# A change to a kernel

A Trainium2 kernel in raw Bass. Each change is traced through the code before it is run; then its result is given, and at the end why.

## The inputs

From the reference program:

~~~python
D_MODEL = 1024
BATCH = 1
SEQ = 1024
DEPTH = 1
CHUNK = 64
N_MIXERS = 4
EPS = 1e-6
D_FF = 2816
NEG_INF = -1e30
HGRN_HEADS = 8
HGRN_HEAD_DIM = D_MODEL // HGRN_HEADS
GLA_HEADS = 4
GLA_KEY_DIM = D_MODEL // 2
GLA_VALUE_DIM = D_MODEL
GLA_HEAD_K = GLA_KEY_DIM // GLA_HEADS
GLA_HEAD_V = GLA_VALUE_DIM // GLA_HEADS
GLA_GATE_RANK = 16
GLA_GATE_NORMALIZER = 16.0
ATTN_HEADS = 16
ATTN_HEAD_DIM = D_MODEL // ATTN_HEADS
LEFT_CHUNKS = 8
BAND = (LEFT_CHUNKS + 1) * CHUNK
REL_CLIP = 2 * CHUNK
N_REL = REL_CLIP + CHUNK
LRU_WIDTH = D_MODEL
LRU_HEADS = 4
LRU_BLOCK = LRU_WIDTH // LRU_HEADS
CONV_WIDTH = 4
LRU_C = 8.0
kernel_name = 'hybrid_chunk_causal_encoder'
_drawn_inputs = setup_inputs
def setup_inputs(seed: int = 0) -> dict:
    key = jax.random.key(seed)
    keys = iter(jax.random.split(key, 32))
    def normal(shape, scale):
        return scale * jax.random.normal(next(keys), shape, jnp.float32)
    n_a, n_b, n_c, n_d = [len(range(m, DEPTH, N_MIXERS)) for m in range(N_MIXERS)]
    d = D_MODEL
    a0 = jax.random.uniform(next(keys), (n_d, LRU_WIDTH), jnp.float32, minval=0.9, maxval=0.999)
    return {
        'x': normal((BATCH, SEQ, d), 1.0),
        'ffn_w_gate_up': normal((DEPTH, 2, d, 2 * D_FF), d ** -0.5),
        'ffn_w_down': normal((DEPTH, 2, D_FF, d), D_FF ** -0.5),
        'norm_gains': 1.0 + normal((DEPTH, 3, d), 0.02),
        'final_norm_gain': 1.0 + normal((d,), 0.02),
        'hgrn_w_in': normal((n_a, d, 4 * d), d ** -0.5),
        'hgrn_lower_bound_logits': normal((DEPTH + 1, d), 0.5),
        'hgrn_norm_gain': 1.0 + normal((n_a, HGRN_HEAD_DIM), 0.02),
        'hgrn_w_out': normal((n_a, d, d), d ** -0.5),
        'gla_w_in': normal((n_b, d, 2 * GLA_KEY_DIM + 2 * GLA_VALUE_DIM), d ** -0.5),
        'gla_w_gate_down': normal((n_b, d, GLA_GATE_RANK), d ** -0.5),
        'gla_w_gate_up': normal((n_b, GLA_GATE_RANK, GLA_KEY_DIM), GLA_GATE_RANK ** -0.5),
        'gla_gate_bias': normal((n_b, GLA_KEY_DIM), 0.1),
        'gla_norm_gain': 1.0 + normal((n_b, GLA_HEAD_V), 0.02),
        'gla_w_out': normal((n_b, GLA_VALUE_DIM, d), GLA_VALUE_DIM ** -0.5),
        'attn_w_qkv': normal((n_c, d, 3 * d), d ** -0.5),
        'attn_rel_bias': normal((n_c, ATTN_HEADS, N_REL), 0.1),
        'attn_w_out': normal((n_c, d, d), d ** -0.5),
        'lru_w_in': normal((n_d, d, 2 * LRU_WIDTH), d ** -0.5),
        'lru_conv_w': normal((n_d, CONV_WIDTH, LRU_WIDTH), CONV_WIDTH ** -0.5),
        'lru_conv_b': normal((n_d, LRU_WIDTH), 0.02),
        'lru_w_a': normal((n_d, LRU_HEADS, LRU_BLOCK, LRU_BLOCK), LRU_BLOCK ** -0.5),
        'lru_b_a': normal((n_d, LRU_WIDTH), 0.02),
        'lru_w_x': normal((n_d, LRU_HEADS, LRU_BLOCK, LRU_BLOCK), LRU_BLOCK ** -0.5),
        'lru_b_x': normal((n_d, LRU_WIDTH), 0.02),
        'lru_lambda': jnp.log(a0) - jnp.log1p(-a0),
        'lru_w_out': normal((n_d, LRU_WIDTH, d), LRU_WIDTH ** -0.5),
    }
def setup_inputs(seed=0):
    import zlib
    import numpy as np
    out = dict(_drawn_inputs(seed))
    spreads = {}
    factors = {'norm_gains': 3.004, 'final_norm_gain': 2.703, 'hgrn_norm_gain': 5.301}
    for name, (base, spread) in spreads.items():
        noise = np.random.default_rng([zlib.crc32(name.encode()), seed]).standard_normal(out[name].shape)
        drawn = base * np.exp(spread * noise) if base else spread * noise
        out[name] = __import__('jax').numpy.asarray(drawn.astype(out[name].dtype))
    for name, factor in factors.items():
        out[name] = (out[name] * factor).astype(out[name].dtype)
    return out
~~~

## The kernel

This version passes the check below. Parts that the changes do not touch are left out, as marked.

~~~python
from contextlib import ExitStack
import concourse.bass as bass
from concourse import mybir
F32 = mybir.dt.float32
F32R = mybir.dt.float32r
U32 = mybir.dt.uint32
ALU = mybir.AluOpType
ACT = mybir.ActivationFunctionType
P = 128
T = 1024
HALF = 512
LO, UP = slice(0, HALF), slice(HALF, T)
BOTH = (LO, UP)
D = 1024
DT = D // P
FF = 2816
FT = FF // P
GROUPS = FT // 2
HEADS = 8
NC = T // P
ROUNDS = (32, 8, 2)
NR = len(ROUNDS)
Q_LEN = tuple((3 - j) * P // 4 for j in range(3))
Q_OFF = tuple(sum(Q_LEN[:j]) for j in range(3))
QW = sum(Q_LEN)
Q_ALL = NC * QW
PW = 256
HALVES = 2 * (NR + 1)
SEL = 3 * 2 * NR + 4
OPS = NR + 2
MASKS = tuple((b, b) for b in ROUNDS) + ((1, 2),)
M_OFF = tuple(sum(P // step for _, step in MASKS[:n]) for n in range(len(MASKS) + 1))
HD = D // HEADS
QSCALE = float(HD) ** -0.5
EPS = 1e-6
V_NORM, V_FINAL, V_LOGIT0, V_LOGIT1, V_HEAD = 0, 3 * DT, 4 * DT, 5 * DT, 6 * DT
NVEC = V_HEAD + 1
L_MAX, L_E0, L_E1, L_SUM, L_INV, L_LB, L_ONE_MINUS, L_MINUS = range(8)
LN_EXP = "natural_log_exp_and_others"
TINY = 2.0 ** -60
def hgrn2_trunk(nc, x, w_gate_up, w_down, norm_gains, final_gain, w_in, lb_logits, head_gain,
                w_out, out):
    ctx = ExitStack()
    with ctx:
        def sb(stack, name, shape, dt=F32):
            return stack.enter_context(nc.sbuf_tensor(name, shape, dt))
        def sem(name):
            return ctx.enter_context(nc.semaphore(name))
        h_hi = sb(ctx, "h_hi", [P, DT, T], F32R)
        h_lo = sb(ctx, "h_lo", [P, DT, T], F32R)
        col_hi = sb(ctx, "col_hi", [P, 2, DT, P], F32R)
        col_lo = sb(ctx, "col_lo", [P, 2, DT, P], F32R)
# ... lines 53 to 57 left out
        gains = sb(ctx, "gains", [P, NVEC])
        lbv = sb(ctx, "lbv", [P, 8, HEADS])
        vec_rows = sb(ctx, "vec_rows", [NVEC, P])
        eps = sb(ctx, "eps", [P, 1])
        ffn_mem = ExitStack()
        xT = sb(ffn_mem, "xT", [P, DT, T])
# ... lines 64 to 74 left out
        mix_mem = ExitStack()
        og = sb(mix_mem, "og", [P, HEADS, T])
        sig_a = sb(mix_mem, "sig_a", [P, T])
        sig_q = sb(mix_mem, "sig_q", [P, T])
# ... lines 79 to 103 left out
        bank = [ctx.enter_context(nc.psum_tensor(f"bank{i}", [P, T], F32)) for i in range(4)]
        x_park = nc.dram_tensor("x_park", (P, DT * T), F32, kind="Internal").ap()
# ... lines 106 to 130 left out
            def __init__(self, tag):
                self.squared = sem(f"{tag}_squared")
                self.added = sem(f"{tag}_added")
                self.summed = sem(f"{tag}_summed")
                self.log = sem(f"{tag}_log")
                self.rstd = sem(f"{tag}_rstd")
                self.scaled = sem(f"{tag}_scaled")
                self.hi = sem(f"{tag}_hi")
                self.lo = [sem(f"{tag}_lo_even"), sem(f"{tag}_lo_odd")]
# ... lines 140 to 157 left out
        MIX0 = 4 * GROUPS
        OUT0 = MIX0 + 4 * HEADS
        FFN0 = OUT0 + DT
        rows_as_cols = [row[:].rearrange("p t (k c) -> p t k c", c=P) for row in (row_hi, row_lo)]
# ... lines 162 to 175 left out
        m_ops = sem("m_decayed_operands")
        m_lvl = sem("m_scores_done")
        m_sel = sem("m_scores_selected")
        m_vturn = sem("m_v_turned")
        m_vnat = sem("m_v_rows")
        m_kturn = sem("m_k_turned")
        m_knat = sem("m_k_rows")
        m_qexp = sem("m_exp_cum")
        m_qcum = sem("m_q_cum")
        m_upd = sem("m_state_products")
        m_state = sem("m_state_steps")
        m_o = sem("m_o_done")
        m_osq = sem("m_o_squared")
        m_osq_hi = sem("m_o_squared_hi")
        m_osq_lo = sem("m_o_squared_lo")
        m_osum = sem("m_o_summed")
        m_hlog = sem("m_head_log")
        m_hrstd = sem("m_head_rstd")
        m_norm = sem("m_o_normed")
        m_gated = sem("m_gated")
        m_zero = sem("m_buffers_zeroed")
        m_seen = sem("m_level_wait_passed")
        s_seen = sem("load_wait_passed")
        g_hi = sem("gated_hi_made")
        g_lo = sem("gated_lo_made")
        o_last = sem("mixer_last_units_first_half")
        o_add = sem("mixer_x_added")
        def addr(eng, value):
            return value if isinstance(value, int) else eng.snap(value)
        def load_col(eng, src, n, r, started=True, alone=False):
            if started:
                eng.wait_ge(s_clo, n - 3)
            if alone:
                eng.sem_inc(s_seen, 1)
            eng.dma_start(col_raw[:, r], src.rearrange("(k p) c -> p k c", p=P)).then_inc(s_cload[r], 16)
        def split_hi_col(eng, n, r, started=True, hi=col_hi, back=2):
            eng.wait_ge(s_cload[r], (n - r) * 4 + 16)
            if started:
                eng.wait_ge(s_cdone, n - back + 1)
            eng.activation(hi[:, r % 2], col_raw[:, r], ACT.Copy).then_inc(s_chi, 1)
        def split_lo_col(eng, n, r, hi=col_hi, lo=col_lo):
            eng.wait_ge(s_chi, n + 1)
            eng.tensor_tensor(lo[:, r % 2], col_raw[:, r], hi[:, r % 2].bitcast(F32),
                              ALU.subtract).then_inc(s_clo, 1)
        def pe_three(eng, dst, w_hi, w_lo, a_hi, a_lo, first, last, over=BOTH):
            for n, a in enumerate((a_hi, a_lo)):
                for s in over:
                    eng.matmul(dst[:, s], w_hi, a[:, s], start=first and n == 0, stop=False)
            for s in over:
                mm = eng.matmul(dst[:, s], w_lo, a_hi[:, s], start=False, stop=last)
            return mm
        def pe_col_tile(eng, r, k, dst, over=BOTH, split=(col_hi, col_lo)):
            return pe_three(eng, dst, split[0][:, r % 2, k], split[1][:, r % 2, k], h_hi[:, k], h_lo[:, k],
                            k == 0, k == DT - 1, over)
        def pe_col_unit(eng, n, r, dst, between=None):
            eng.wait_ge(s_clo, n + 1)
            for k in range(DT):
                mm = pe_col_tile(eng, r, k, dst)
                if k == DT - 1:
                    mm.then_inc(s_cdone, 1)
                if between:
                    between(k)
        def pe_first_units(eng, n, nm, split, sum_after=3):
            for c, s in enumerate(BOTH):
                for k in range(DT):
                    eng.wait_ge(nm.lo[k % 2], 4 * c + k // 2 + 1)
                    for u in range(2):
                        if c == 0 and k == 0:
                            eng.wait_ge(s_clo, n + u + 1)
                        mm = pe_col_tile(eng, u, k, bank[u], (s,), split)
                        if c == 1 and k == DT - 1:
                            mm.then_inc(s_cdone, 1)
                    if c == 0 and k == sum_after:
                        pe_norm_sum(eng, nm, 1, bank[2])
        sq_buf = (silu_g, prod)
        def act_square(eng, nm, c, d, ready=None, count=None):
            if ready is not None:
                eng.wait_ge(ready, count)
            q = DT * c + d
            if d >= 2:
                eng.wait_ge(nm.added, q - 1)
            eng.activation(sq_buf[d % 2][:, BOTH[c]], xT[:, d, BOTH[c]], ACT.Square).then_inc(nm.squared, 1)
        def dve_add_square(eng, nm, c, d):
            q = DT * c + d
            s = BOTH[c]
            eng.wait_ge(nm.squared, q + 1)
            if d:
                eng.wait_ge(nm.added, q)
                eng.tensor_tensor(sumsq[:, s], sumsq[:, s], sq_buf[d % 2][:, s], ALU.add).then_inc(nm.added, 1)
            else:
                eng.tensor_copy(sumsq[:, s], sq_buf[0][:, s]).then_inc(nm.added, 1)
        def pe_norm_sum(eng, nm, c, dst):
            eng.wait_ge(nm.added, DT * (c + 1))
            eng.matmul(dst[:, BOTH[c]], ones[:], sumsq[:, BOTH[c]], start=True, stop=True).then_inc(nm.summed, 1)
        def pe_square_sum(eng, nm, dst, tiles):
            for d in tiles:
                eng.wait_ge(nm.squared, d + 1)
                eng.matmul(dst[:, LO], ones[:], sq_buf[d % 2][:, LO],
                           start=d == 0, stop=d == DT - 1).then_inc(nm.added, 1)
        def act_rstd(eng, nm, c, src, ready=None):
            s = BOTH[c]
            eng.wait_ge(*(ready or (nm.summed, c + 1)))
            eng.activation(rstd[:, s], src[:, s], ACT.Ln, bias=eps[:], scale=1.0 / D).then_inc(nm.log, 1)
            eng.wait_ge(nm.log, c + 1)
            eng.activation(rstd[:, s], rstd[:, s], ACT.Exp, scale=-0.5).then_inc(nm.rstd, 1)
        def gain_col(which, d):
            v = V_NORM + which * DT + d
            return gains[:, v:v + 1]
        def dve_scale(eng, nm, which, c, d):
            s = BOTH[c]
            if d == 0:
                eng.wait_ge(nm.rstd, c + 1)
            if d >= 2:
                eng.wait_ge(nm.hi, DT * c + d - 1)
                eng.wait_ge(nm.lo[d % 2], 4 * c + d // 2)
            eng.scalar_tensor_tensor(out=sq_buf[d % 2][:, s], in0=xT[:, d, s], scalar=gain_col(which, d),
                                     in1=rstd[:, s], op0=ALU.mult, op1=ALU.mult).then_inc(nm.scaled, 1)
        def act_h_hi(eng, nm, c, d):
            eng.wait_ge(nm.scaled, DT * c + d + 1)
            eng.activation(h_hi[:, d, BOTH[c]], sq_buf[d % 2][:, BOTH[c]], ACT.Copy).then_inc(nm.hi, 1)
        def h_lo_part(eng, nm, c, d):
            s = BOTH[c]
            eng.wait_ge(nm.hi, DT * c + d + 1)
            eng.tensor_tensor(h_lo[:, d, s], sq_buf[d % 2][:, s], h_hi[:, d, s].bitcast(F32),
                              ALU.subtract).then_inc(nm.lo[d % 2], 1)
        def dve_h_tile(eng, nm, which, c, d):
            dve_scale(eng, nm, which, c, d)
            if d % 2:
                h_lo_part(eng, nm, c, d - 1)
        def act_early_slot(eng, slot, r):
            split_hi_col(eng, slot + r, r, slot > 0, back=4)
        def pool_norm(eng, nm, slot):
            for c in range(2):
                for d in range(1, DT, 2):
                    h_lo_part(eng, nm, c, d)
                split_lo_col(eng, slot + 2 + c, 2 + c)
        def sp_ffn(sp, f):
            wgu = w_gate_up[0, f.which]
            wd = w_down[0, f.which]
            def step(g, first=False):
                cols = [wgu[:, bass.ds(addr(sp, g * 2 * P + c0), P)] for c0 in (0, FF, P, FF + P)]
                rows = [wd[bass.ds(addr(sp, g * 2 * P + j * P), P), :] for j in range(2)]
                for j in range(4):
                    load_col(sp, cols[j], f.slot0 + 4 * g + j, j, not (first and f is ffn_a))
                for j in range(2):
                    if not first:
                        sp.wait_ge(f.rlo, 2 * g + j - 1)
                    elif f is ffn_b and j == 0:
                        sp.wait_ge(m_gated, HEADS)
                    sp.dma_start(row_raw[:, j], rows[j]).then_inc(f.rload[j], 16)
            step(0, True)
            with sp.Fori(1, GROUPS) as g:
                step(g)
        def pe_ffn(pe, f):
            def down(m):
                pe.wait_ge(f.rlo, 2 * m + 2)
                pe.wait_ge(f.alo, 2 * m + 2)
                for d in range(DT):
# ... lines 334 to 340 left out
                    elif d == 3:
                        pe.wait_ge(f.silu, 2 * m + 3)
                    else:
                        pe.wait_ge(f.xadd, DT * m + d - 3)
                    for t in range(2):
# ... lines 346 to 367 left out
            def step(g, last=False):
                n = f.slot0 + 4 * g
                pe.wait_ge(f.silu, 2 * g - 1)
                pe.wait_ge(f.prod, 2 * g - 1)
                pe_col_unit(pe, n, 0, bank[0])
                down(g - 1)
                for j in (1, 2, 3):
                    pe.wait_ge(f.xadd, DT * (g - 1) + 4 + j)
                    if not last or j < 3:
                        pe_col_unit(pe, n + j, j, bank[j])
                if last:
                    pe.wait_ge(s_clo, n + 4)
                    for c in range(2):
                        for k in range(DT):
                            mm = pe_col_tile(pe, 3, k, bank[3], (BOTH[c],))
                        mm.then_inc(s_cdone if c else f.last_up, 1)
            pe_first_units(pe, f.slot0, f.norm, rows_as_cols, DT - 1 if f is ffn_a else 4)
            for j in (2, 3):
                pe_col_unit(pe, f.slot0 + j, j, bank[j])
# ... lines 387 to 390 left out
        def act_ffn(act, f):
            def silu(g, t):
                act.wait_ge(s_cdone, f.slot0 + 4 * g + 2 * t + 1)
                if not (isinstance(g, int) and g == 0 and t == 0):
                    act.wait_ge(f.prod, 2 * g + t)
                act.activation(silu_g[:], bank[2 * t][:], ACT.Silu).then_inc(f.silu, 1)
            def hidden_hi(g, t):
                act.wait_ge(f.prod, 2 * g + t + 1)
                act.activation(act_hi[:, t], prod[:], ACT.Copy).then_inc(f.ahi, 1)
            def step(g, first=False, last=False):
                n = f.slot0 + 4 * g
                if not first:
                    split_hi_col(act, n + 1, 1)
                silu(g, 0)
                if not first:
                    split_hi_col(act, n + 2, 2)
                if first:
                    act.wait_ge(s_cdone, f.slot0 + 2)
                else:
                    act.wait_ge(f.down, DT * g)
                for t in range(2):
                    act.wait_ge(f.rload[t], 16 * g + 16)
                    act.activation(row_hi[:, t], row_raw[:, t], ACT.Copy).then_inc(f.rhi, 1)
                hidden_hi(g, 0)
                if not first:
                    split_hi_col(act, n + 3, 3)
                silu(g, 1)
                if not last:
                    split_hi_col(act, n + 4, 0)
                    hidden_hi(g, 1)
                else:
                    for c, s in enumerate(BOTH):
                        act.wait_ge(f.last_prod, c + 1)
                        act.activation(act_hi[:, 1, s], prod[:, s], ACT.Copy).then_inc(f.last_ahi, 1)
# ... lines 425 to 428 left out
        DVE_SCALES = (4, 5)
# ... lines 430 to 460 left out
        def pool_ffn(pool, f):
            def step(g, first=False, last=False):
                n = f.slot0 + 4 * g
                if not first:
                    split_lo_col(pool, n + 1, 1)
                    split_lo_col(pool, n + 2, 2)
                for t in range(2):
                    pool.wait_ge(f.rhi, 2 * g + t + 1)
                    pool.tensor_tensor(row_lo[:, t], row_raw[:, t], row_hi[:, t].bitcast(F32),
                                       ALU.subtract).then_inc(f.rlo, 1)
                if not first:
                    split_lo_col(pool, n + 3, 3)
                if not last:
                    split_lo_col(pool, n + 4, 0)
# ... lines 475 to 478 left out
        def dve_ffn(dve, f, scale):
            def down(m):
                for d in range(DT):
                    dve.wait_ge(f.down, DT * m + d + 1)
                    dve.scalar_tensor_tensor(out=xT[:, d], in0=bank[(1 + d) % 4][:], scalar=0.5,
                                             in1=xT[:, d], op0=ALU.mult, op1=ALU.add).then_inc(f.xadd, 1)
# ... lines 485 to 500 left out
            def step(g, first=False, last=False):
                if not first:
                    down(g - 1)
                for t in range(1 if last else 2):
                    if first and t == 0:
                        dve.wait_ge(f.norm.lo[1], DT)
                    else:
                        dve.wait_ge(f.alo, 2 * g + t)
                    dve.wait_ge(f.silu, 2 * g + t + 1)
                    dve.wait_ge(s_cdone, f.slot0 + 4 * g + 2 * t + 2)
                    dve.tensor_tensor(prod[:], silu_g[:], bank[2 * t + 1][:], ALU.mult).then_inc(f.prod, 1)
                    dve.wait_ge(f.ahi, 2 * g + t + 1)
                    dve.tensor_tensor(act_lo[:, t], prod[:], act_hi[:, t].bitcast(F32),
                                      ALU.subtract).then_inc(f.alo, 1)
            def last_hidden():
                dve.wait_ge(f.alo, 2 * GROUPS - 1)
                dve.wait_ge(f.silu, 2 * GROUPS)
                for c, s in enumerate(BOTH):
                    if c == 0:
                        dve.wait_ge(f.last_up, 1)
                    else:
                        dve.wait_ge(s_cdone, f.slot0 + 4 * GROUPS)
                    dve.tensor_tensor(prod[:, s], silu_g[:, s], bank[3][:, s], ALU.mult).then_inc(f.last_prod, 1)
                    dve.wait_ge(f.last_ahi, c + 1)
                    dve.tensor_tensor(act_lo[:, 1, s], prod[:, s], act_hi[:, 1, s].bitcast(F32),
                                      ALU.subtract).then_inc(f.last_alo, 1)
            step(0, True)
            with dve.Fori(1, GROUPS - 1) as g:
# ... lines 529 to 533 left out
        def round_bank(n):
            return {3: bank[0], 5: bank[0], 7: bank[3]}.get(n, small)
        def key_blocks(ap, b):
            return ap.rearrange("p (a j x) -> p a j x", j=4, x=b)[:, :, 0:3, :]
        def queries_after(ap, b, j):
            return ap.rearrange("p c (a y) -> p c a y", y=4 * b)[:, :, :, (j + 1) * b:4 * b]
        def by_tile(ap):
            return ap.rearrange("p (c t) -> p c t", t=P)
        def query_place(n, j):
            tiles = work[:, n % 2, T:T + Q_ALL].rearrange("p (c w) -> p c w", w=QW)
            return tiles[:, :, Q_OFF[j]:Q_OFF[j] + Q_LEN[j]].rearrange("p c (a y) -> p c a y", y=(3 - j) * ROUNDS[n])
        def sp_mixer(sp):
            def step(i):
                cols = [w_in[0][:, bass.ds(addr(sp, i * P + c0), P)] for c0 in (D, 0, 2 * D, 3 * D)]
                for j in range(4):
                    load_col(sp, cols[j], MIX0 + 4 * i + j, j, alone=True)
            step(0)
            sp.wait_ge(ffn_a.xadd, DT * (GROUPS + 1))
            sp.dma_start(x_park, xT[:].rearrange("p d t -> p (d t)")).then_inc(s_park, 16)
            with sp.Fori(1, HEADS) as i:
                step(i)
        def pe_mixer(pe):
            def updates(h):
                pe.wait_ge(m_knat, 2 * h + 2)
                pe.wait_ge(m_vnat, 2 * h + 2)
                pe.wait_ge(m_sel, SEL * (h + 1))
                for c in range(NC - 1):
                    mm = pe.matmul(small[:, c * P:(c + 1) * P], k_nat[:, c], v_nat[:, c],
                                   start=True, stop=True)
                mm.then_inc(m_upd, 1)
            def outputs(h):
                pe.wait_ge(m_qcum, h + 1)
                pe.wait_ge(m_state, 7 * h + 7)
                for c in range(NC):
                    s = slice(c * P, (c + 1) * P)
                    mm = pe.matmul(bank[3][:, s], v_nat[:, c], scores[:, s], start=True, stop=c == 0)
                    if c:
                        mm = pe.matmul(bank[3][:, s], state[:, c], q_cum[:, s], start=False, stop=True)
                mm.then_inc(m_o, 1)
            def head_sum(h):
                pe.wait_ge(m_osq_lo, h + 1)
                for s in BOTH:
                    pe.matmul(small[:, s], ones_r[:], osq_hi[:, s], start=True, stop=False)
                for s in BOTH:
                    mm = pe.matmul(small[:, s], ones_r[:], osq_lo[:, s], start=False, stop=True)
                mm.then_inc(m_osum, 1)
# ... lines 580 to 596 left out
            def turn_keys(h, half):
                if half == 0:
                    pe.wait_ge(m_ops, OPS * (h + 1))
                    pe.wait_ge(m_sel, SEL * h + 6 * NR + 2)
                turn(k_end, half, small[:, BOTH[half]], m_kturn)
            def last_round(i, half):
                n = 2 * NR + half
                if half == 0:
                    pe.wait_ge(m_ops, OPS * i + NR + 1)
                    pe.wait_ge(m_sel, SEL * i + 3 * (n - 1))
                else:
                    pe.wait_ge(m_vnat, 2 * i + 2)
                for c in range(4):
                    t = 4 * half + c
                    mm = pe.matmul(round_bank(n)[:, c * PW:c * PW + QW], k_t[:, t * P:(t + 1) * P],
                                   q_all[:, t], start=True, stop=True)
                mm.then_inc(m_lvl, 1)
            def turn(src, half, place, done):
                for c in range(4):
                    mm = pe.transpose(place[:, c * P:(c + 1) * P],
                                      src[:, half * HALF + c * P:half * HALF + (c + 1) * P], ident[:])
                mm.then_inc(done, 1)
            def step(i, first=False):
                n = MIX0 + 4 * i
                if first:
                    pe_first_units(pe, n, norms[1], mix_first)
                else:
                    pe.wait_ge(m_sel, SEL * (i - 1) + 6 * NR)
                    pe_col_unit(pe, n, 0, bank[0], between=lambda k: turn_keys(i - 1, k // 2) if k in (1, 3) else None)
                    updates(i - 1)
                    pe.wait_ge(m_og, i)
                    pe_col_unit(pe, n + 1, 1, bank[1])
                    outputs(i - 1)
                def in_v(k):
                    if k == 3:
                        head_sum(i - 1)
                    if k == 5:
                        score(i, 0)
                    if k == 7:
                        score(i, 1)
                def in_g(k):
                    if k % 2 and not first:
                        score(i, 2 + k // 2)
                    elif k in (3, 5, 7) and first:
                        score(i, (k - 3) // 2, k == 3)
                if first:
                    pe_col_unit(pe, n + 2, 2, bank[3])
                else:
                    pe.wait_ge(m_sigf, i + 1)
                    pe_col_unit(pe, n + 2, 2, bank[0], between=in_v)
                pe.wait_ge(m_q, i + 1)
                pe_col_unit(pe, n + 3, 3, bank[1], between=in_g)
                pe.wait_ge(m_vt, i + 1)
                if not first:
                    pe.wait_ge(m_norm, i)
                if first:
                    score(i, 3)
                turn(v_t, 0, bank[3][:, LO], m_vturn)
                turn(v_t, 1, bank[3][:, UP], m_vturn)
                if first:
                    score(i, 4)
                    score(i, 5)
                last_round(i, 0)
                last_round(i, 1)
            step(0, True)
            with pe.Fori(1, HEADS) as i:
                step(i)
            def out_tiles(u, heads):
                for k in heads:
                    if u == 0:
                        pe.wait_ge(g_lo, k + 1)
                    mm = pe_col_tile(pe, u, k, bank[u])
                if k == DT - 1:
                    mm.then_inc(s_cdone, 1)
            turn_keys(HEADS - 1, 0)
            turn_keys(HEADS - 1, 1)
            pe.wait_ge(s_clo, OUT0 + 1)
            pe.wait_ge(m_sel, SEL * (HEADS - 1) + 6 * NR)
            out_tiles(0, (0,))
            updates(HEADS - 1)
            out_tiles(0, (1, 2))
            outputs(HEADS - 1)
            out_tiles(0, range(3, 5))
            head_sum(HEADS - 1)
            out_tiles(0, range(5, DT - 1))
            pe.wait_ge(s_clo, OUT0 + 2)
            pe.wait_ge(m_og, HEADS)
            out_tiles(1, range(0, DT - 2))
            out_tiles(0, (DT - 1,))
            out_tiles(1, (DT - 2, DT - 1))
        def act_mixer(act):
            def exp(i, n):
                act.wait_ge(m_dif, OPS * i + n + 1)
                if n < NR:
                    keys = work[:, n % 2, 0:T].rearrange("p (a y) -> p a y", y=4 * ROUNDS[n])[:, :, 0:3 * ROUNDS[n]]
                    act.activation(keys, keys, ACT.Exp)
                    part = work[:, n % 2, T:T + Q_ALL]
                elif n == NR:
                    part = work[:, 1, T:T + HALF]
                else:
                    part = work[:, 1, 0:T]
                act.activation(part, part, ACT.Exp).then_inc(m_exp, 1)
            def o_square(h):
                act.wait_ge(m_o, h + 1)
                act.activation(logf[:], bank[3][:], ACT.Square).then_inc(m_osq, 1)
                act.wait_ge(m_osq, h + 1)
                act.activation(osq_hi[:], logf[:], ACT.Copy).then_inc(m_osq_hi, 1)
            def sigmoid_q(i):
                act.wait_ge(s_cdone, MIX0 + 4 * i + 2)
                act.activation(sig_q[:], bank[1][:], ACT.Sigmoid).then_inc(m_sigq, 1)
            def key_rows(h):
                for half in range(2):
                    act.wait_ge(m_kturn, 2 * h + half + 1)
                    act.activation(k_nat[:, 4 * half:4 * half + 4],
                                   small[:, BOTH[half]].rearrange("p (c v) -> p c v", v=P),
                                   ACT.Copy).then_inc(m_knat, 1)
            def head_rstd(h):
                act.wait_ge(m_osum, h + 1)
                act.activation(sig_q[:], small[:], ACT.Ln, bias=eps[:], scale=1.0 / HD).then_inc(m_hlog, 1)
                act.wait_ge(m_hlog, h + 1)
                act.activation(sig_q[:], sig_q[:], ACT.Exp, scale=-0.5).then_inc(m_hrstd, 1)
            def step(i, first=False):
                n = MIX0 + 4 * i
                if not first:
                    split_hi_col(act, n + 1, 1)
                    key_rows(i - 1)
                act.wait_ge(s_cdone, n + 1)
                if not first:
                    act.wait_ge(m_og, i)
                act.activation(sig_a[:], bank[0][:], ACT.Sigmoid).then_inc(m_sigf, 1)
                if first:
                    sigmoid_q(i)
                act.preload_act_table_set(LN_EXP)
                act.wait_ge(m_sigf, i + 1)
                act.activation(logf[:], sig_a[:], ACT.Ln, bias=lbv[:, L_LB, bass.ds(i, 1)],
                               scale=lbv[:, L_ONE_MINUS, bass.ds(i, 1)]).then_inc(m_logf, 1)
                if not first:
                    split_hi_col(act, n + 2, 2)
                act.wait_ge(m_cum, i + 1)
                if not first:
                    act.wait_ge(m_state, 7 * i)
                act.activation(tile_dec[:], cum[:, P - 1:T:P], ACT.Exp).then_inc(m_tdec, 1)
                if not first:
                    sigmoid_q(i)
                    act.preload_act_table_set(LN_EXP)
                exp(i, 0)
                if not first:
                    o_square(i - 1)
                exp(i, 1)
                if not first:
                    split_hi_col(act, n + 3, 3)
                act.activation(q_cum[:], cum[:], ACT.Exp).then_inc(m_qexp, 1)
                if not first:
                    act.wait_ge(m_q, i + 1)
                    head_rstd(i - 1)
                act.wait_ge(s_cdone, n + 3)
                act.activation(v_t[:], bank[3 if first else 0][:], ACT.Copy).then_inc(m_vt, 1)
                split_hi_col(act, n + 4, 0)
                for m in (2, 3, 4):
                    exp(i, m)
                act.wait_ge(s_cdone, n + 4)
                act.wait_ge(m_k, i + 1)
                act.activation(sig_a[:], bank[1][:], ACT.Sigmoid).then_inc(m_sigg, 1)
                for half in range(2):
                    act.wait_ge(m_vturn, 2 * i + half + 1)
                    act.activation(v_nat[:, 4 * half:4 * half + 4],
                                   bank[3][:, BOTH[half]].rearrange("p (c v) -> p c v", v=P),
                                   ACT.Copy).then_inc(m_vnat, 1)
            step(0, True)
            with act.Fori(1, HEADS) as i:
                step(i)
            act.wait_ge(s_cdone, OUT0)
            for h in range(HEADS - 1):
                if h == 0:
                    key_rows(HEADS - 1)
                if h == 2:
                    act.preload_act_table_set(LN_EXP)
                    split_hi_col(act, OUT0 + 1, 1)
                act.wait_ge(m_gated, h + 1)
                act.activation(h_hi[:, h], og[:, h], ACT.Copy).then_inc(g_hi, 1)
                if h == 4:
                    o_square(HEADS - 1)
            head_rstd(HEADS - 1)
            act.wait_ge(m_gated, HEADS)
            act.activation(h_hi[:, HEADS - 1], og[:, HEADS - 1], ACT.Copy).then_inc(g_hi, 1)
        def pool_mixer(pool):
            def exponents(i, n):
# ... lines 784 to 787 left out
                elif n == 2:
                    pool.wait_ge(m_lvl, HALVES * i + 2)
                else:
                    pool.wait_ge(m_lvl, HALVES * i + 4)
                if n == NR:
                    pairs = cum[:].rearrange("p (a two) -> p a two", two=2)
                    pool.tensor_tensor(work[:, 1, T:T + HALF].rearrange("p (a o) -> p a o", o=1),
                                       pairs[:, :, 1:2], pairs[:, :, 0:1], ALU.subtract).then_inc(m_dif, 1)
                    return
                if n > NR:
                    c3 = cum[:].rearrange("p (c t) -> p c t", t=P)
                    pool.tensor_tensor(work[:, 1, 0:T].rearrange("p (c t) -> p c t", t=P),
                                       c3[:, :, P - 1:P].broadcast_to([P, NC, P]), c3,
                                       ALU.subtract).then_inc(m_dif, 1)
                    return
                b = ROUNDS[n]
                c4 = key_blocks(cum[:], b)
                pool.tensor_tensor(key_blocks(work[:, n % 2, 0:T], b),
                                   c4[:, :, :, b - 1:b].broadcast_to([P, T // (4 * b), 3, b]), c4, ALU.subtract)
                for j in range(3):
                    after = queries_after(by_tile(cum[:]), b, j)
                    groups = cum[:].rearrange("p (c a y) -> p c a y", c=NC, y=4 * b)
                    ref = groups[:, :, :, (j + 1) * b - 1:(j + 1) * b]
                    op = pool.tensor_tensor(query_place(n, j), after,
                                            ref.broadcast_to([P, NC, P // (4 * b), (3 - j) * b]), ALU.subtract)
                op.then_inc(m_dif, 1)
            def step(i, first=False):
                n = MIX0 + 4 * i
                if not first:
                    split_lo_col(pool, n + 1, 1)
                    split_lo_col(pool, n + 2, 2)
                pool.wait_ge(m_cum, i + 1)
                exponents(i, 0)
                exponents(i, 1)
                if not first:
                    split_lo_col(pool, n + 3, 3)
                exponents(i, 2)
                split_lo_col(pool, n + 4, 0)
                exponents(i, 3)
                exponents(i, 4)
            step(0, True)
            with pool.Fori(1, HEADS) as i:
                step(i)
            split_lo_col(pool, OUT0 + 1, 1)
        def dve_mixer(dve):
            def state_chain(h):
                dve.wait_ge(m_upd, h + 1)
                dve.wait_ge(m_tdec, h + 1)
                dve.tensor_copy(state[:, 1], small[:, 0:P]).then_inc(m_state, 1)
                for c in range(1, NC - 1):
                    dve.wait_ge(m_state, 7 * h + c)
                    dve.scalar_tensor_tensor(out=state[:, c + 1], in0=state[:, c],
                                             scalar=tile_dec[:, c:c + 1],
                                             in1=small[:, c * P:(c + 1) * P],
                                             op0=ALU.mult, op1=ALU.add).then_inc(m_state, 1)
            def square_lo(h):
                dve.wait_ge(m_osq_hi, h + 1)
                dve.tensor_tensor(osq_lo[:], logf[:], osq_hi[:].bitcast(F32), ALU.subtract).then_inc(m_osq_lo, 1)
            def gate(h):
                dve.wait_ge(m_hrstd, h + 1)
                dve.scalar_tensor_tensor(out=sig_q[:], in0=bank[3][:],
                                         scalar=gains[:, V_HEAD:V_HEAD + 1], in1=sig_q[:],
                                         op0=ALU.mult, op1=ALU.mult).then_inc(m_norm, 1)
                dve.wait_ge(m_og, h + 1)
                dve.wait_ge(m_norm, h + 1)
                dve.tensor_tensor(og[:, bass.ds(h, 1)], og[:, bass.ds(h, 1)],
                                  sig_q[:].rearrange("p (o t) -> p o t", o=1),
                                  ALU.mult).then_inc(m_gated, 1)
            def operands(i, n):
# ... lines 857 to 873 left out
            def select(i, n):
                r, half = n // 2, n % 2
                tokens = scores[:, half * HALF:(half + 1) * HALF]
                done = 3 * n - max(n - 2 * NR, 0)
                for j in range(3 if r < NR else 2):
                    if not (isinstance(i, int) and i == 0 and done + j == 0):
                        dve.wait_ge(m_sel, SEL * i + done + j)
                    if j == 0:
                        dve.wait_ge(m_lvl, HALVES * i + n + 1)
# ... lines 883 to 892 left out
                    elif j == 0:
                        place = by_tile(tokens)
                        mask = ident[:].bitcast(U32).rearrange("p (o t) -> p o t", o=1).broadcast_to([P, 4, P])
                        src = tiles[:, :, 0:P]
                    else:
                        place = tokens.rearrange("p (c a two) -> p c a two", c=4, two=2)[:, :, :, 1:2]
                        mask = masks[:, M_OFF[NR]:M_OFF[NR + 1]].bitcast(U32).rearrange(
# ... lines 900 to 902 left out
            def step(i, first=False):
                n = MIX0 + 4 * i
                if not first:
                    dve.wait_ge(m_kturn, 2 * i)
                dve.wait_ge(m_sigf, i + 1)
                dve.tensor_scalar(k_t[:], sig_a[:], lbv[:, L_MINUS, bass.ds(i, 1)],
                                  lbv[:, L_ONE_MINUS, bass.ds(i, 1)], ALU.mult, ALU.add).then_inc(m_k, 1)
                if not first:
                    state_chain(i - 1)
                dve.wait_ge(m_logf, i + 1)
                for c in range(NC):
                    s = slice(c * P, (c + 1) * P)
                    cs = dve.tensor_tensor_scan(cum[:, s], ones[:], logf[:, s], 0.0, ALU.mult, ALU.add)
                cs.then_inc(m_cum, 1)
                dve.wait_ge(m_sigq, i + 1)
                dve.scalar_tensor_tensor(out=q_all[:, :, 0:P], in0=by_tile(sig_q[:]), scalar=QSCALE, in1=by_tile(bank[1][:]),
                                         op0=ALU.mult, op1=ALU.mult).then_inc(m_q, 1)
                dve.wait_ge(m_q, i + 1)
                if not first:
                    square_lo(i - 1)
                operands(i, 0)
                if first:
                    select(i, 0)
                    operands(i, 1)
                else:
                    operands(i, 1)
                    select(i, 0)
                select(i, 1)
                if not first:
                    gate(i - 1)
                select(i, 2)
                operands(i, 2)
                select(i, 3)
                operands(i, 3)
                select(i, 4)
                operands(i, 4)
                select(i, 5)
                for m in (6, 7):
                    select(i, m)
                dve.wait_ge(m_qexp, i + 1)
                dve.tensor_tensor(by_tile(q_cum[:]), by_tile(q_cum[:]), q_all[:, :, 0:P], ALU.mult).then_inc(m_qcum, 1)
                dve.wait_ge(m_sigg, i + 1)
                if first:
                    dve.wait_ge(s_park, 16)
                dve.tensor_tensor(og[:, bass.ds(i, 1)], sig_a[:].rearrange("p (o t) -> p o t", o=1),
                                  bank[1][:].rearrange("p (o t) -> p o t", o=1),
                                  ALU.mult).then_inc(m_og, 1)
            for done in norms[1].lo:
                dve.wait_ge(done, DT)
            dve.memset(scores[:], 0.0).then_inc(m_zero, 1)
            dve.memset(work[:, :, 0:T], 0.0).then_inc(m_zero, 1)
            dve.wait_ge(m_zero, 2)
            step(0, True)
            with dve.Fori(1, HEADS) as i:
                step(i)
            def gated_lo(h):
                dve.wait_ge(g_hi, h + 1)
                dve.tensor_tensor(h_lo[:, h], og[:, h], h_hi[:, h].bitcast(F32),
                                  ALU.subtract).then_inc(g_lo, 1)
            for h in range(4):
                gated_lo(h)
            state_chain(HEADS - 1)
            gated_lo(4)
            square_lo(HEADS - 1)
            for h in range(5, HEADS - 1):
                gated_lo(h)
            gate(HEADS - 1)
            gated_lo(HEADS - 1)
        def act_out(act, nm):
            for d in range(DT - 2):
                split_hi_col(act, OUT0 + d + 2, (d + 2) % 4)
                act_square(act, nm, 0, d, o_add, d + 1)
            act_square(act, nm, 0, 6, o_add, 7)
            act_square(act, nm, 0, 7, o_add, 8)
            for d in range(DT - 2):
                act_square(act, nm, 1, d)
            for n in (FFN0, FFN0 + 1):
                split_hi_col(act, n, n % 4, False, rows_as_cols[0])
            act_rstd(act, nm, 0, bank[1])
            for d in range(4):
                act_h_hi(act, nm, 0, d)
            act_square(act, nm, 1, 6, o_add, 9)
            for d in (4, 5):
                act_h_hi(act, nm, 0, d)
            act_square(act, nm, 1, 7, o_add, 10)
            for d in (6, 7):
                act_h_hi(act, nm, 0, d)
            act_early_slot(act, FFN0, 2)
            act_rstd(act, nm, 1, bank[2])
            for d in range(DT):
                act_h_hi(act, nm, 1, d)
            act_early_slot(act, FFN0, 3)
        def dve_out(dve, nm, which):
            def x_add(d, s):
                dve.tensor_tensor(xT[:, d, s], xT[:, d, s], bank[d % 4][:, s], ALU.add).then_inc(o_add, 1)
# ... lines 998 to 1021 left out
        def act_gain(eng, c, d):
            s = BOTH[c]
            eng.activation(xT[:, d, s], xT[:, d, s], ACT.Copy,
                           scale=gains[:, V_FINAL + d:V_FINAL + d + 1]).then_inc(s_gained, 1)
        def pool_final(eng):
            done = 0
            for c in range(2):
                for d in range(DVE_SCALES[c], DT):
                    done += 1
                    eng.wait_ge(norms[3].rstd, c + 1)
                    eng.wait_ge(s_gained, done)
                    eng.tensor_tensor(xT[:, d, BOTH[c]], xT[:, d, BOTH[c]], rstd[:, BOTH[c]],
                                      ALU.mult).then_inc(s_final[1], 1)
        DVE_PLACES = (4, 6)
        ACT_PLACES = (0, 1, 2, 3, 5, 7)
        def wait_placed(eng, t):
            who = 0 if t in DVE_PLACES else 1
            eng.wait_ge(s_placed_out[who], (DVE_PLACES, ACT_PLACES)[who].index(t) + 1)
        @block.sync
        def _(sp):
            for t in range(NC):
                if t == 4:
                    sp.dma_start(vec_rows[V_NORM:V_FINAL], norm_gains[0].rearrange("w (a p) -> (w a) p", p=P)).then_inc(s_vec, 16)
                    sp.dma_start(vec_rows[V_FINAL:V_LOGIT0], final_gain.rearrange("(a p) -> a p", p=P)).then_inc(s_vec, 16)
                    sp.dma_start(vec_rows[V_LOGIT0:V_HEAD], lb_logits.rearrange("w (a p) -> (w a) p", p=P)).then_inc(s_vec, 16)
                    sp.dma_start(vec_rows[V_HEAD:NVEC], head_gain).then_inc(s_vec, 16)
                if t >= 4:
                    sp.wait_ge(s_turned, t - 3)
                sp.dma_start(stage[:, t % 4], x[0, t * P:(t + 1) * P, :]).then_inc(s_xload[t % 4], 16)
            sp_ffn(sp, ffn_a)
            sp_mixer(sp)
            sp.wait_ge(s_park, 16)
            for d in range(4):
                load_col(sp, w_out[0][:, d * P:(d + 1) * P], OUT0 + d, d)
            for d in range(DT):
                sp.wait_ge(g_lo, d + 1)
                sp.dma_start(xT[:, d], x_park[:, d * T:(d + 1) * T]).then_inc(s_back[d], 16)
            for d in range(4, DT):
                load_col(sp, w_out[0][:, d * P:(d + 1) * P], OUT0 + d, d % 4)
            sp_ffn(sp, ffn_b)
            for t in range(NC):
                wait_placed(sp, t)
                sp.dma_start(out[0, t * P:(t + 1) * P, :], stage[:, t % 4]).then_inc(s_out[t % 4], 16)
            for done in s_out:
                sp.wait_ge(done, 16 * NC // 4)
        @block.gpsimd
        def _(pool):
            pool.memset(ones[:], 1.0).then_inc(s_ones, 1)
            pool.memset(eps[:], EPS).then_inc(s_eps, 1)
            pool.memset(ident[:], 0.0).then_inc(s_ident, 1)
            pool.memset(masks[:], 1.0).then_inc(s_mask, 1)
            pool.wait_ge(s_ident, 1)
            pool.affine_select(out=ident[:], in_=ident[:], compare_op=ALU.not_equal, fill=1.0, base=0,
                               pattern=[[-1, P]], channel_multiplier=1).then_inc(s_ident, 1)
            for n, (b, step) in enumerate(MASKS):
                m = masks[:, M_OFF[n]:M_OFF[n + 1]]
                pool.wait_ge(s_mask, 2 * n + 1)
                pool.affine_select(out=m, in_=m, compare_op=ALU.is_ge, fill=0.0, base=0,
                                   pattern=[[-step, P // step]], channel_multiplier=1).then_inc(s_mask, 1)
                pool.wait_ge(s_mask, 2 * n + 2)
# ... lines 1082 to 1103 left out
            def place(t):
                act.wait_ge(s_turned, t + 1)
                act.activation(xT[:, :, t * P:(t + 1) * P], bank[1][:].rearrange("p (d t) -> p d t", t=P),
                               ACT.Copy).then_inc(s_placed[1], 1)
# ... lines 1108 to 1145 left out
        def _(dve):
            def place(t):
                dve.wait_ge(s_turned, t + 1)
                dve.tensor_copy(xT[:, :, t * P:(t + 1) * P],
                                bank[0][:].rearrange("p (d t) -> p d t", t=P)).then_inc(s_placed[0], 1)
# ... lines 1151 to 1157 left out
            dve.wait_ge(s_lb, 1)
            dve.tensor_tensor(lbv[:, L_E0], l0, lbv[:, L_MAX], ALU.subtract).then_inc(s_lb, 1)
            dve.tensor_tensor(lbv[:, L_E1], l1, lbv[:, L_MAX], ALU.subtract).then_inc(s_lb, 1)
            place(4)
            place(6)
# ... lines 1163 to 1169 left out
            dve.tensor_scalar(lbv[:, L_ONE_MINUS], lbv[:, L_LB], -1.0, 1.0, ALU.mult, ALU.add).then_inc(s_lb, 1)
            dve.tensor_scalar(lbv[:, L_MINUS], lbv[:, L_LB], 1.0, None, ALU.subtract).then_inc(s_lb, 1)
            dve.wait_ge(s_lb, 8)
            dve.tensor_scalar(lbv[:, L_LB], lbv[:, L_LB], TINY, None, ALU.max).then_inc(s_lb, 1)
# ... lines 1174 to 1187 left out
            def scale_turn(c, d):
                if c == 0 and d in (2, 3):
                    return
                if c == 0 and d in (4, 5):
                    d -= 2
                if d == 0:
                    dve.wait_ge(norms[3].rstd, c + 1)
                if d < DVE_SCALES[c]:
                    dve.scalar_tensor_tensor(out=xT[:, d, BOTH[c]], in0=xT[:, d, BOTH[c]],
                                             scalar=gains[:, V_FINAL + d:V_FINAL + d + 1],
                                             in1=rstd[:, BOTH[c]], op0=ALU.mult,
                                             op1=ALU.mult).then_inc(s_final[0], 1)
# ... lines 1200 to 1205 left out
        def _(pe):
# ... lines 1207 to 1234 left out
            for c in range(2):
                for d in (DT - 2, DT - 1):
# ... lines 1237 to 1239 left out
                    for k in range(DT):
                        mm = pe_col_tile(pe, d, k, bank[d % 4], (BOTH[c],))
                        if k == DT - 1:
                            mm.then_inc(o_last if c == 0 else s_cdone, 1)
                        if c == 1 and d == DT - 2 and k == 3:
                            pe_norm_sum(pe, norms[2], 0, bank[1])
            pe_ffn(pe, ffn_b)
            pe_norm_sum(pe, norms[3], 1, bank[2])
            for t in range(NC):
                if t >= 2:
                    wait_placed(pe, t - 2)
                for d in range(DT):
                    if t % 4 == 0:
                        by_dve = DVE_SCALES[t // 4]
                        if d < by_dve:
                            pe.wait_ge(s_final[0], (t // 4) * DVE_SCALES[0] + d + 1)
                        else:
                            pe.wait_ge(s_final[1], (t // 4) * (DT - DVE_SCALES[0]) + d - by_dve + 1)
                    mm = pe.transpose(bank[t % 2][:, d * P:(d + 1) * P], xT[:, d, t * P:(t + 1) * P],
                                      ident[:])
                mm.then_inc(s_outturn, 1)
_INS = ['x', 'ffn_w_gate_up', 'ffn_w_down', 'norm_gains', 'final_norm_gain', 'hgrn_w_in',
        'hgrn_lower_bound_logits', 'hgrn_norm_gain', 'hgrn_w_out']
def kernel(**inputs):
# ... lines 1264 to 1268 left out
    for name in _INS:
        a = np.ascontiguousarray(inputs[name])
        arrays[f"in_{name}"] = a
        args.append(nc.dram_tensor(f"in_{name}", a.shape, mybir.dt.from_np(a.dtype), kind="ExternalInput").ap())
    args.append(nc.dram_tensor("trunk_out", (1, T, D), F32, kind="ExternalOutput").ap())
# ... lines 1274 to 1277 left out
~~~

## The check

Each version is built for the chip and then run in the instruction-level simulator with its race detector on. The run must end, and the outputs must be finite and agree with the reference within bounds. A version can fail by a data race, a semaphore race, a deadlock, NaN or inf, wrong values, a read of memory that it has not written, or a refusal by the build. The simulator fills memory that was never written with NaN and refuses most reads of bytes that still belong to an earlier tile. The race detector takes semaphore waits and drains, with what follows from them, as order. Queue order serves between TensorE's matmuls and transposes, except in the row-tile case below; on another engine it does not order a compute instruction's write after an earlier compute instruction's read, whatever the distance. It also counts as data races, when nothing orders them, two engines on one PSUM bank and 32-partition quadrant, reads included; two matmuls from different row tiles of one tiling mode into one bank and quadrant; and two Pool instructions in which different Q7 cores both read or both write the same 16 partitions, the cores being counted from each operand's start partition. A wait on an engine's compute instruction covers its earlier compute instructions. Most reads of SBUF or PSUM bytes last written under another tensor's name are refused, padding included.

## Change 1, to the kernel above

~~~diff
--- before.py
+++ after.py
@@ -197,6 +197,7 @@
         m_seen = sem("m_level_wait_passed")
         s_seen = sem("load_wait_passed")
         g_hi = sem("gated_hi_made")
+        g_lo_first = sem("gated_lo_made_of_head_0")
         g_lo = sem("gated_lo_made")
         o_last = sem("mixer_last_units_first_half")
         o_add = sem("mixer_x_added")
@@ -664,7 +665,7 @@
             def out_tiles(u, heads):
                 for k in heads:
                     if u == 0:
-                        pe.wait_ge(g_lo, k + 1)
+                        wait_gated(pe, k)
                     mm = pe_col_tile(pe, u, k, bank[u])
                 if k == DT - 1:
                     mm.then_inc(s_cdone, 1)
@@ -828,7 +829,16 @@
             step(0, True)
             with pool.Fori(1, HEADS) as i:
                 step(i)
+            gated_lo(pool, 0, g_lo_first)
             split_lo_col(pool, OUT0 + 1, 1)
+        def wait_gated(eng, h):
+            if h == 0:
+                eng.wait_ge(g_lo_first, 1)
+            else:
+                eng.wait_ge(g_lo, h)
+        def gated_lo(eng, h, done):
+            eng.wait_ge(g_hi, h + 1)
+            eng.tensor_tensor(h_lo[:, h], og[:, h], h_hi[:, h].bitcast(F32), ALU.subtract).then_inc(done, 1)
         def dve_mixer(dve):
             def state_chain(h):
                 dve.wait_ge(m_upd, h + 1)
@@ -955,19 +965,15 @@
             step(0, True)
             with dve.Fori(1, HEADS) as i:
                 step(i)
-            def gated_lo(h):
-                dve.wait_ge(g_hi, h + 1)
-                dve.tensor_tensor(h_lo[:, h], og[:, h], h_hi[:, h].bitcast(F32),
-                                  ALU.subtract).then_inc(g_lo, 1)
-            for h in range(4):
-                gated_lo(h)
+            for h in range(1, 4):
+                gated_lo(dve, h, g_lo)
             state_chain(HEADS - 1)
-            gated_lo(4)
+            gated_lo(dve, 4, g_lo)
             square_lo(HEADS - 1)
             for h in range(5, HEADS - 1):
-                gated_lo(h)
+                gated_lo(dve, h, g_lo)
             gate(HEADS - 1)
-            gated_lo(HEADS - 1)
+            gated_lo(dve, HEADS - 1, g_lo)
         def act_out(act, nm):
             for d in range(DT - 2):
                 split_hi_col(act, OUT0 + d + 2, (d + 2) % 4)
@@ -1054,7 +1060,7 @@
             for d in range(4):
                 load_col(sp, w_out[0][:, d * P:(d + 1) * P], OUT0 + d, d)
             for d in range(DT):
-                sp.wait_ge(g_lo, d + 1)
+                wait_gated(sp, d)
                 sp.dma_start(xT[:, d], x_park[:, d * T:(d + 1) * T]).then_inc(s_back[d], 16)
             for d in range(4, DT):
                 load_col(sp, w_out[0][:, d * P:(d + 1) * P], OUT0 + d, d % 4)
~~~

### Trace

1. Hunks in order.
 - A new semaphore `g_lo_first` is declared.
 - `out_tiles` (PE) replaces `pe.wait_ge(g_lo, k + 1)` with `wait_gated(pe, k)`.
 - The Pool mixer gains `gated_lo(pool, 0, g_lo_first)` before `split_lo_col(pool, OUT0 + 1, 1)`. It reads `og[:, 0]` and `h_hi[:, 0]` and writes `h_lo[:, 0]`.
 - `wait_gated` and `gated_lo` become functions of the trunk.
 - The DVE tail loses head 0 and increments `g_lo` for heads 1 to 7 only.
 - The SP reload of `xT[:, d]` waits through `wait_gated(sp, d)`.

2. Names. `gated_lo` and `wait_gated` are defined at the indent of `pool_mixer` and `dve_mixer`. `pe_mixer` and `pool_mixer` are written earlier but call them only when the engine blocks run, so late binding resolves them. The old local `gated_lo` in `dve_mixer` is removed, so nothing printed there shadows the new one, and its three-argument calls match. The semaphore's name string is new among those printed. The printed semaphores stand under the 256 on the core, of which some are reserved.

3. Counts on `g_lo`. DVE increments it for h = 1, 2, 3, then 4, then 5, 6, then 7, so after head h the value is h. `wait_gated` for h = 1 asks for 1, for h = 4 asks for 4, for h = 7 asks for 7. Each value is met exactly when that head is done. `g_lo_first` gets one increment from Pool and is waited at 1. Each semaphore has one incrementing engine and is never cleared in the printed lines, so no two different increments can satisfy one wait.

4. Would a wait elsewhere still want `g_lo` at 8? The printed waits are the two altered ones. Parts of `dve_out` and of the PE, Pool and ACT blocks are left out; nothing is assumed of them.

5. Is the new Pool instruction legal? It is a `tensor_tensor` subtract with operands `og[:, 0]` (F32, 128 by 1024), `h_hi[:, 0].bitcast(F32)`, and output `h_lo[:, 0]` (F32R). `h_lo_part` runs on Pool in `pool_norm` with the same kind of operands and this same output tensor. All operands are in SBUF, so the bar on GpSimd touching PSUM is not met. All three start at partition 0, so each Q7 core stays in its own 16 partitions.

6. Is `og[:, 0]` final, and `h_hi[:, 0]` written, when Pool reads them? Pool waits `g_hi >= 1`. ACT gives that on `act.activation(h_hi[:, h], og[:, h], ACT.Copy)` for h = 0, after `act.wait_ge(m_gated, 1)`. `m_gated` comes from the DVE instruction that last writes `og[:, 0]`. Thus DVE write, ACT read and write, and Pool read form a chain of waits. Both reads are under the names that wrote the bytes.

7. Does Pool overwrite `h_lo[:, 0]` while PE still uses it for the mixer projections? ACT runs `act.wait_ge(s_cdone, OUT0)` before the loop that raises `g_hi`. `s_cdone` at OUT0 means the last mixer column unit has finished; units complete on one TensorE queue. Pool's wait on `g_hi` inherits that, so the write follows every such matmul.

8. Does PE still see both parts of head 0? `out_tiles(0, (0,))` runs `g_lo_first >= 1`, whose Pool instruction comes after `g_hi >= 1`. So `h_hi[:, 0]` and `h_lo[:, 0]` are both covered. For k = 1 the wait is `g_lo >= 1`, whose DVE increment followed `g_hi >= 2`; for k = 7, `g_lo >= 7` followed `g_hi >= 8`. `out_tiles(1, range(0, 6))` has no wait of its own, but PE has already waited for heads 0 to 6 in its order. The last call uses heads 6 and 7 after `out_tiles(0, (7,))`.

9. The old wait for k = 0 also covered all earlier DVE work of step 7. Does PE now write a bank that DVE reads? `bank[0]` is read by selects 3 and 5. PE waits `m_sel >= SEL * 7 + 18`, and six selects of three give 18, so select 5 is finished. ACT's copy of `bank[0]` to `v_t` is behind `m_vt`, waited before the turns in step 7. `updates(7)` writes `small` after `m_sel >= 22 * 8` (18 + 4 selects per head, all eight heads), `m_knat >= 16` and `m_vnat >= 16`. `outputs(7)` waits `m_qcum >= 8` and `m_state >= 56`. `bank[1]` in `out_tiles(1, ...)` waits `m_og >= 8`. None of these needed the removed DVE order.

10. The SP reload. `og` and `xT` are the first tensors of two stacks with equal shape, and the first `og` write waits `s_park`, which points to shared bytes; the stack closing is not printed. If they coincide, `xT[:, 0]` lands on `og[:, 0]`. Who else uses that slice late? DVE's gate of head 0 is before `m_gated` 1, ACT's read before `g_hi` 1, and Pool's read before `g_lo_first`. The DMA issued after `g_lo_first >= 1` follows all three. For d = 1, `g_lo >= 1` is DVE's read of `og[:, 1]`; for d = 7, `g_lo >= 7` is DVE's read of `og[:, 7]`. After the loop SP has still waited for DVE's last mixer instruction, so the later `row_raw` loads keep their order.

11. Deadlock. Pool now stops at `g_hi >= 1` before splitting OUT0+1. ACT reaches `g_hi` 1 after `key_rows(7)`, needing `m_kturn` 16, which PE raises in `turn_keys` before `out_tiles`. No Pool work after the stop feeds that: the OUT0 low split was the `n + 4` split of step 7 (MIX0 + 28 + 4 = OUT0). PE then takes head 0 and runs `updates(7)`; DVE does heads 1 to 3 with `g_hi` 2 to 4 and enters `state_chain(7)`. ACT's `split_hi_col` at h = 2 needs the OUT0+1 load, whose `s_clo` need is only OUT0-2, and `s_cdone` OUT0. PE takes heads 1 and 2 at `g_lo` 2, then `outputs(7)`, which frees ACT's `o_square` placed after `g_hi` 5. DVE does head 4, PE heads 3 and 4, DVE `square_lo`, PE `head_sum`. PE's heads 5 and 6 need `g_lo` 6, given before `gate(7)`. `head_rstd`, `gate`, `g_hi` 8 and `g_lo` 7 close the chain. Pool's OUT0+1 split needs ACT's h = 2 work, already later than `g_hi` 1, so the new stop adds no cycle.

12. Pool neighbours. Before the new instruction Pool's `exponents(7, 4)` writes `work`; afterwards `split_lo_col` writes `col_lo[:, 1]`. Neither overlaps `og`, `h_hi` or `h_lo`. The skill page's warning that Pool cores do not wait for one another between instructions concerns bytes another core wrote; none are shared here.

13. Later writers of `h_lo[:, 0]` in the third norm must already follow PE's reads, and PE's reads follow `g_lo_first`, so the Pool write is ordered before them.

14. Weighing. No fault was found. The riskiest new access is Pool's write of `h_lo[:, 0]` with the reload over `og[:, 0]`; `eng.wait_ge(g_hi, h + 1)` and `eng.wait_ge(g_lo_first, 1)` close both sides. The remaining doubt is a left-out use of `g_lo`. The forecast is a pass.

Verdict before the run: it passes the check (chance of passing: 93 in 100).

### Result

The version passed the check.

## Why change 1 passed

A near version failed with a data race:

~~~text
RaceCondition: Single-core race (core 0)
WRITE(xT) without proper synchronization with prior op READ(og) which is Pool instruction #246, but this WRITE is only synchronized with Pool instructions through #245. The current op is SDMA packets on HWDGE queue of SP (qSPDynamicHW) engines 0,1,2,3,4,5,6,7,8,9,10,11,12,13,14,15 (#115 on engine 0).
Prior Instruction I-522 :  PL TensorTensor wait:S[gated_hi_made]>=1 out=[dt.float32r@h_lo_set:[[8192, 128], [1, 1024]]] in=[dt.float32@og_set:[[8192, 128], [1, 1024]], dt.float32@h_hi_set:[[8192, 128], [1, 1024]]] op=AluOpType.subtract  update:S[gated_lo_made_of_head_0]++1
[cut]
~~~

From that version to this one:

~~~diff
--- before.py
+++ after.py
@@ -666,8 +666,5 @@
                 for k in heads:
                     if u == 0:
-                        if k == 0:
-                            pe.wait_ge(g_lo_first, 1)
-                        else:
-                            pe.wait_ge(g_lo, k)
+                        wait_gated(pe, k)
                     mm = pe_col_tile(pe, u, k, bank[u])
                 if k == DT - 1:
@@ -835,4 +832,9 @@
             gated_lo(pool, 0, g_lo_first)
             split_lo_col(pool, OUT0 + 1, 1)
+        def wait_gated(eng, h):
+            if h == 0:
+                eng.wait_ge(g_lo_first, 1)
+            else:
+                eng.wait_ge(g_lo, h)
         def gated_lo(eng, h, done):
             eng.wait_ge(g_hi, h + 1)
@@ -1059,5 +1061,5 @@
                 load_col(sp, w_out[0][:, d * P:(d + 1) * P], OUT0 + d, d)
             for d in range(DT):
-                sp.wait_ge(g_lo, d + 1)
+                wait_gated(sp, d)
                 sp.dma_start(xT[:, d], x_park[:, d * T:(d + 1) * T]).then_inc(s_back[d], 16)
             for d in range(4, DT):
~~~

The risky place is the reload on SP: `sp.dma_start(xT[:, d], x_park[:, d * T:(d + 1) * T])` reuses bytes that held `og`. With head 0 moved to Pool, the last reader of `og[:, 0]` is a Pool instruction, which `g_lo` no longer counts. The line that keeps it right is `wait_gated(sp, d)`: for d = 0 it waits `g_lo_first` at 1, raised by that Pool subtract, and for d = 1 to 7 it waits `g_lo` at d, which DVE reaches on finishing head d.

The near version kept `sp.wait_ge(g_lo, d + 1)` there. At d = 0 that is met by DVE's head 1, which follows nothing of Pool's new read. Its message reports this: WRITE(xT) against READ(og) of Pool instruction #246, I-522, the one that updates `gated_lo_made_of_head_0`, with Pool ordered only through #245. The reload of d = 0 is likely the write, since the message prints no slice. The same line would also ask for `g_lo` at 8, while DVE gives 7, so SP would wait for ever at d = 7 (not run).

The deciding rule, in the check and the message, is that a write to reused bytes must be ordered after the instruction that last read them; the code shows which engine's instruction that is.

On a chip. No chip run of this version is shown, and a pass in the simulator leaves that open.

The trace in hindsight. The forecast was right. Step 10 decided it: it named the Pool read of `og[:, 0]` and the wait on `g_lo_first` before the reload. Its recounts hold: `g_lo` ends at 7, SEL is 22, `m_state` is waited at 56, and MIX0 + 28 + 4 is OUT0. Step 10 left open whether `xT` and `og` share bytes, as the stack's closing is left out; the near version's message settles that they do. Step 4's doubt about a left-out wait on `g_lo` at 8 is settled by the run ending. Step 13 asserted the order of later `h_lo[:, 0]` writers without quoting a wait; the race detector found none unordered.

To carry over. When one item of a loop moves to another engine with its own semaphore, recheck every wait on the old count, including a DMA that reuses the bytes the moved instruction reads, for both the right engine and a reachable value.
